# A change to a kernel

A Trainium2 kernel in Tile. Each change is traced through the code before it is run; then its result is given, and at the end why.

## The inputs

From the reference program:

~~~python
D_MODEL = 1024
BATCH = 1
SEQ = 512
DEPTH = 2
DEC_BATCH = 1
DEC_SEQ = 256
PAST_LEN = 128
N_MIXERS = 2
N_FOURIER_LAYERS = (DEPTH + 1) // 2
N_GDN_LAYERS = DEPTH // 2
FNET_GROUP_DIM = 128
FNET_GROUPS = D_MODEL // FNET_GROUP_DIM
GDN_HEAD_DIM = 128
GDN_HEADS = D_MODEL // GDN_HEAD_DIM
GDN_QK_DIM = GDN_HEADS * GDN_HEAD_DIM
GDN_V_DIM = GDN_HEADS * GDN_HEAD_DIM
GDN_QKV_DIM = 2 * GDN_QK_DIM + GDN_V_DIM
GDN_PROJ_DIM = GDN_QKV_DIM + GDN_V_DIM + 4 * GDN_HEADS
CONV_K = 5
CHUNK = 64
FFN_DIM = ((8 * D_MODEL + 3 * 256 - 1) // (3 * 256)) * 256
EPS = 1e-6
kernel_name = 'hybrid_fnet_gdn_adaln_encoder'
_drawn_inputs = setup_inputs
def setup_inputs(seed: int = 0) -> dict:
    key = jax.random.key(seed)
    ks = jax.random.split(key, 24)
    D = D_MODEL
    def nrm(k, shape, scale):
        return jax.random.normal(k, shape, jnp.float32) * scale
    dt = jnp.exp(jax.random.uniform(ks[13], (N_GDN_LAYERS, 2, GDN_HEADS), jnp.float32,
                                    minval=math.log(1e-3), maxval=math.log(1e-1)))
    return {
        'x_prompt': nrm(ks[0], (BATCH, SEQ, D), 1.0),
        'x_sample': nrm(ks[1], (DEC_BATCH, DEC_SEQ, D), 1.0),
        'c_prompt': nrm(ks[2], (BATCH, D), 1.0),
        'c_sample': nrm(ks[3], (DEC_BATCH, D), 1.0),
        'ada_w': nrm(ks[4], (DEPTH, D, 6 * D), 0.5 * D ** -0.5),
        'ada_b': nrm(ks[5], (DEPTH, 6 * D), 0.02),
        'norm_mix_g': 1.0 + nrm(ks[6], (DEPTH, D), 0.02),
        'norm_ffn_g': 1.0 + nrm(ks[7], (DEPTH, D), 0.02),
        'fnet_w': nrm(ks[8], (N_FOURIER_LAYERS, D, D), D ** -0.5),
        'fnet_b': nrm(ks[9], (N_FOURIER_LAYERS, D), 0.02),
        'gdn_w_in': nrm(ks[10], (N_GDN_LAYERS, D, GDN_PROJ_DIM), D ** -0.5),
        'gdn_conv_w': nrm(ks[11], (N_GDN_LAYERS, CONV_K, GDN_QKV_DIM), CONV_K ** -0.5),
        'gdn_a_log': jnp.log(jax.random.uniform(ks[12], (N_GDN_LAYERS, 2, GDN_HEADS), jnp.float32,
                                                minval=1.0, maxval=16.0)),
        'gdn_dt_bias': dt + jnp.log(-jnp.expm1(-dt)),
        'gdn_norm_g': 1.0 + nrm(ks[14], (N_GDN_LAYERS, GDN_HEAD_DIM), 0.02),
        'gdn_w_out': nrm(ks[15], (N_GDN_LAYERS, GDN_V_DIM, D), GDN_V_DIM ** -0.5),
        'ffn_w_gu': nrm(ks[16], (DEPTH, D, 2 * FFN_DIM), D ** -0.5),
        'ffn_w_down': nrm(ks[17], (DEPTH, FFN_DIM, D), FFN_DIM ** -0.5),
        'final_ada_w': nrm(ks[18], (D, 2 * D), 0.5 * D ** -0.5),
        'final_ada_b': nrm(ks[19], (2 * D,), 0.02),
        'final_norm_g': 1.0 + nrm(ks[20], (D,), 0.02),
    }
def setup_inputs(seed=0):
    import zlib
    import numpy as np
    out = dict(_drawn_inputs(seed))
    spreads = {}
    factors = {'norm_mix_g': 7.861,
     'norm_ffn_g': 7.021,
     'fnet_b': 8.0,
     'gdn_norm_g': 25.971,
     'final_norm_g': 9.345,
     'final_ada_b': 2.966}
    for name, (base, spread) in spreads.items():
        noise = np.random.default_rng([zlib.crc32(name.encode()), seed]).standard_normal(out[name].shape)
        drawn = base * np.exp(spread * noise) if base else spread * noise
        out[name] = __import__('jax').numpy.asarray(drawn.astype(out[name].dtype))
    for name, factor in factors.items():
        out[name] = (out[name] * factor).astype(out[name].dtype)
    return out
~~~

## The kernel

This version passes the check below. Parts that the changes do not touch are left out, as marked.

~~~python
import heapq
import math
from contextlib import ExitStack
import numpy as np
import concourse.bass as bass
import concourse.tile as tile
from concourse import mybir
from concourse._compat import with_exitstack
F32 = mybir.dt.float32
F32R = mybir.dt.float32r
AF = mybir.ActivationFunctionType
ALU = mybir.AluOpType
AX = mybir.AxisListType
PSUM = bass.MemoryType.PSUM
DRAM = bass.MemoryType.DRAM
P = 128
D = 1024
KC = D // P
S0, S1 = 512, 256
T = S0 + S1
NT = T // P
SEGS = ((0, S0), (S0, S1))
FFN = 2816
HC = FFN // P
H = 8
EPS = 1e-6
PARTS = ((0, 5), (5, 5), (10, 4), (14, 4), (18, 4))
HT = T // 2
HK = KC // 2
NEV0, NEV1 = S0 // 4 + 1, S1 // 4 + 1
BASE = 16
AT1 = 4
AD = (2, 2)
LEVELS = (16, 32, 64)
UN = (P + 1) * P
LANES = NT * P // BASE
LSTEP = BASE * (P + 1)
NEGBIG = -1e30
HOPS = (1150.0, 1150.0, 1150.0, 1150.0, 1150.0, 1150.0, 1150.0, 2300.0)
PLACES = (16500.0, 19000.0, 24500.0, 27500.0, 33000.0)
SCAN = 35000.0
_TAB = {}
def _tables():
    cols = {}
    parts = []
    def add(name, a):
        cols[name] = (sum(p.shape[1] for p in parts), a.shape[1])
        parts.append(a.astype(np.float32))
# ... lines 49 to 79 left out
COLS = _TAB["cols"]
FCOLS = _TAB["fcols"]
GCOLS = _TAB["n"] - FCOLS
# ... lines 83 to 87 left out
):
    nc = tc.nc
    V, A_, G = nc.vector, nc.scalar, nc.gpsimd
    const = ctx.enter_context(tc.tile_pool(name="const", reuse_waits="tile", bufs=1))
    hpool = ctx.enter_context(tc.tile_pool(name="hpool", reuse_waits="tile", bufs=1))
    dram = ctx.enter_context(tc.tile_pool(name="dram", reuse_waits="tile", bufs=1, space=DRAM))
    ident = const.tile([P, P], F32, name="ident")
    nc.sync.dma_start(ident, ident_d)
    ones = const.tile([P, P], F32, name="ones")
    V.memset(ones, 1.0)
    eps = const.tile([P, 1], F32, name="eps")
    V.memset(eps, EPS)
    lnq = const.tile([P, 1], F32, name="lnq")
    V.memset(lnq, -0.5 * math.log(P))
    def mm(out, lhsT, rhs, start=True, stop=True, **kw):
        return nc.tensor.matmul(out, lhsT, rhs, start=start, stop=stop, **kw)
    def ln_exp_tables(after):
        with tc.issue_after(after.ins):
            return nc.scalar.preload_act_table_set("natural_log_exp_and_others")
    weights = {}
    def weight_pools(stack, stg, parts):
        for name, bufs in (("stg", stg), ("wh", parts), ("wl", parts)):
            weights[name] = stack.enter_context(tc.tile_pool(name="w" + name, reuse_waits="tile", bufs=bufs))
    def split_w(src):
        n = src.shape[1]
        wh = weights["wh"].tile([P, HK, P], F32R, name="wh")
        wl = weights["wl"].tile([P, HK, P], F32R, name="wl")
        with tc.high_priority():
            A_.copy(wh[:, :n], src)
            V.tensor_tensor(wl[:, :n], src, wh[:, :n].bitcast(F32), ALU.subtract)
        return wh, wl
    def fetch(w2d, k0, kc, m0):
        stg = weights["stg"].tile([P, KC, P], F32, name="stg")
        if m0 is None:
            nc.sync.dma_start(stg, w2d[k0 * P : (k0 + 1) * P, :].rearrange("p (k n) -> p k n", n=P))
        else:
            nc.sync.dma_start(stg[:, :kc, :], w2d[k0 * P : (k0 + kc) * P, m0 : m0 + P].rearrange("(k p) n -> p k n", p=P))
        return stg
    def load_block(w2d, k0, kc, m0):
        stg = fetch(w2d, k0, kc, m0)
        ah, al = [], []
        step = kc if kc <= HK else (kc + 1) // 2
        for a in range(0, kc, step):
            n = min(step, kc - a)
            wh, wl = split_w(stg[:, a : a + n])
            ah += [wh[:, k] for k in range(n)]
            al += [wl[:, k] for k in range(n)]
        return ah, al
    def bank(pool, g=None):
        if pool.name == "ppr1":
            return pool.tile([P, SEGS[g][1]], F32, name=f"pr{g}", bufs=2 - g)
        return pool.tile([P, 512], F32, name="pr")
    def passes(ps, w, ah, al, first=True, **kw):
        kc = len(ah)
        for k in range(kc):
            for n, (a, b) in enumerate(((w[0], ah), (w[0], al), (w[1], ah))):
                last = mm(ps, a[k], b[k], start=(first and k == 0 and n == 0), stop=(k == kc - 1 and n == 2), **kw)
            yield last
    def product(pool, w, ah, al, kc, tick=None):
        out = []
        for g, (lo, ln) in enumerate(SEGS):
            ps = bank(pool, g)[:, :ln]
            for last in passes(ps, w, [a[:, lo : lo + ln] for a in ah[:kc]], [a[:, lo : lo + ln] for a in al[:kc]]):
                if tick:
                    tick(ln * 3 * 0.421, last)
            out.append(ps)
        return out
    def split_to(ah, al, src, eng=None):
        A_.copy(ah, src)
        (eng or V).tensor_tensor(al, src, ah.bitcast(F32), ALU.subtract)
    hh = [hpool.tile([P, T], F32R, name=f"hh{c}") for c in range(KC)]
    hl = [hpool.tile([P, T], F32R, name=f"hl{c}") for c in range(KC)]
    modT = const.tile([P, 14, KC, 2], F32, name="modT")
    biasT = const.tile([P, 14 * KC], F32, name="biasT")
    gT = const.tile([P, 50], F32, name="gT")
    cwT = const.tile([P, 120], F32, name="cwT")
    csT = const.tile([P, KC, 32], F32, name="csT")
    amod = const.tile([P, 5, KC, 2], F32, name="amod")
    def setup(ps_sm, wk):
        c16 = wk.tile([16, P], F32, name="c16")
# ... lines 168 to 170 left out
        rows = wk.tile([P, P], F32, name="rows")
        nc.scalar.dma_start(rows[0:96, :], ada_b.rearrange("l (s p) -> (l s) p", p=P))
        nc.scalar.dma_start(rows[96:112, :], final_ada_b.rearrange("(s p) -> s p", p=P))
        rows2 = wk.tile([P, P], F32, name="rows2")
# ... lines 175 to 179 left out
        rows3 = wk.tile([P, P], F32, name="rows3")
        nc.scalar.dma_start(rows3[0:120, :], gdn_conv_w.rearrange("l d (s p) -> (l d s) p", p=P))
        V.memset(csT, 0.0)
        pt = ps_sm.tile([P, 512], F32, name="sm")
# ... lines 184 to 186 left out
    def setup_rows(ps_sm, rows, rows2, rows3):
        pt = ps_sm.tile([P, 512], F32, name="sm")
        nc.tensor.transpose(pt[:, 16 : 16 + 112], rows[:112, :], ident[:112, :112])
        nc.tensor.transpose(pt[:, 128 : 128 + 49], rows2[:49, :], ident[:49, :49])
        nc.tensor.transpose(pt[:, 256 : 256 + 120], rows3[:120, :], ident[:120, :120])
        V.tensor_copy(biasT, pt[:, 16 : 16 + 112])
        V.tensor_copy(gT[:, :49], pt[:, 128 : 128 + 49])
        V.tensor_copy(cwT, pt[:, 256 : 256 + 120])
    def ada_steps(s, ps_sm, apool, cuts):
        w2d, c0 = (ada_w[s // 6], (s % 6) * D) if s < 12 else (final_ada_w, (s - 12) * D)
        ps = ps_sm.tile([P, 512], F32, name="sm")
        step = D // cuts
        for k in range(KC):
            for u in range(cuts):
                at = apool.tile([P, step], F32, name="at")
# ... lines 202 to 207 left out
        av = weights["av"].tile([P, 256], F32, name="av")
        V.tensor_copy(av, ps[:, 0:256])
        yield
        pt = ps_sm.tile([P, 512], F32, name="sm")
# ... lines 212 to 220 left out
    def ada(*args):
        for s in args[0]:
            yield from ada_steps(s, *args[1:])
    def advance(gen, n=1000):
        for _ in range(n):
            if next(gen, gen) is gen:
                break
    SH, SC = (0, 3, 6, 9, 12), (1, 4, 7, 10, 13)
    GATE = (2, 5, 8, 11)
    GOFF = (0, 16, 8, 24, 32)
    def make_amod(n):
        V.scalar_tensor_tensor(amod[:, n], modT[:, SC[n]], 1.0,
                               gT[:, GOFF[n] : GOFF[n] + KC].unsqueeze(2).to_broadcast([P, KC, 2]), ALU.add, ALU.mult)
    def rms_scale(xs, psp, sqs, load, pairs=False):
        parts = []
        for c in range(KC):
# ... lines 237 to 244 left out
        rs = sqs()
        if load:
            ins = ln_exp_tables(ins)
        for g, (lo, ln) in enumerate(SEGS):
# ... lines 249 to 254 left out
        return rs
    def modulated(n, c, x, rs, t):
        for g, (lo, ln) in enumerate(SEGS):
            V.scalar_tensor_tensor(t[:, lo : lo + ln], x[:, lo : lo + ln], amod[:, n, c, g : g + 1], rs[:, lo : lo + ln],
                                   ALU.mult, ALU.mult)
        return t
    def norm_h(n, xs, psp, wk, load=True):
        make_amod(n)
        rs = rms_scale(xs, psp, lambda: wk.tile([P, T], F32, name="sq", bufs=4), load)
        for c in range(KC):
            t = modulated(n, c, xs[c], rs, wk.tile([P, T], F32, name="nt", bufs=2))
            for g, (lo, ln) in enumerate(SEGS):
                sh = modT[:, SH[n], c, g : g + 1]
                A_.activation(hh[c][:, lo : lo + ln], t[:, lo : lo + ln], AF.Identity, bias=sh)
                V.scalar_tensor_tensor(hl[c][:, lo : lo + ln], t[:, lo : lo + ln], sh, hh[c][:, lo : lo + ln].bitcast(F32),
                                       ALU.add, ALU.subtract)
    def norm_blocks(n, xs, psp, wk, ext, load=True, pairs=False):
        def scratch():
            return wk.tile([P, T], F32R, name="g").bitcast(F32)
        make_amod(n)
        rs = rms_scale(xs, psp, scratch, load, pairs)
        eh = hh + [ext.tile([P, T], F32R, name=f"eh{i}") for i in range(6)]
        el = hl + [ext.tile([P, T], F32R, name=f"el{i}") for i in range(6)]
        lo, hi = slice(0, HT), slice(HT, T)
        ts = []
        for c in range(HK):
            ts.append([])
            for b in range(2):
                t = modulated(n, c + b * HK, xs[c + b * HK], rs, scratch())
                ts[c].append(t)
                for g, (a, ln) in enumerate(SEGS):
                    A_.activation(t[:, a : a + ln], t[:, a : a + ln], AF.Identity, bias=modT[:, SH[n], c + b * HK, g : g + 1])
                if b == 0:
                    u, v = 12 + c // 2, slice((c % 2) * HT, (c % 2 + 1) * HT)
                    split_to(eh[u][:, v], el[u][:, v], t[:, lo], G)
                else:
                    split_to(eh[c], el[c], t)
        for c in range(HK):
            ta, tb = ts[c]
            t12, t34 = scratch(), scratch()
            V.tensor_tensor(t12[:, lo], ta[:, hi], ta[:, lo], ALU.subtract)
            G.tensor_tensor(t34[:, lo], tb[:, hi], ta[:, hi], ALU.subtract)
            V.tensor_tensor(t12[:, hi], tb[:, hi], t12[:, lo], ALU.subtract)
            G.tensor_tensor(t34[:, hi], tb[:, lo], t12[:, hi], ALU.subtract)
            split_to(eh[4 + c], el[4 + c], t12)
            split_to(eh[8 + c], el[8 + c], t34)
        def half(o, s):
            return [e[:, s] for e in eh[o : o + HK]], [e[:, s] for e in el[o : o + HK]]
        b11 = tuple([e[12 + c // 2][:, (c % 2) * HT : (c % 2 + 1) * HT] for c in range(HK)] for e in (eh, el))
        return {1: b11, 2: half(0, lo), 3: half(0, hi), 5: half(4, lo), 6: half(4, hi), 7: half(8, lo), 4: half(8, hi)}
    def gate_up(wgu, m, blocks, psp, wk):
        stg_g, stg_u = fetch(wgu, 0, KC, m * P), fetch(wgu, 0, KC, FFN + m * P)
        a11, a12, a21, a22 = stg_g[:, :HK], stg_g[:, HK:], stg_u[:, :HK], stg_u[:, HK:]
        def comb(eng, a, b, op):
            t = wk.tile([P, HK, P], F32, name="ws", bufs=4)
            with tc.high_priority():
                eng.tensor_tensor(t, a, b, op)
            return t
        s1 = comb(G, a21, a22, ALU.add)
        s3 = comb(G, a11, a21, ALU.subtract)
        left = {1: split_w(a11), 2: split_w(a12)}
        s2 = comb(V, s1, a11, ALU.subtract)
        left[6] = split_w(s2)
        left[7] = split_w(s3)
        left[5] = split_w(s1)
        left[4] = split_w(a22)
        left[3] = split_w(comb(V, a12, s2, ALU.subtract))
        def block(n, ps, first=True):
            wh, wl = left[n]
            for _ in passes(ps[:, :HT], ([wh[:, k] for k in range(HK)], [wl[:, k] for k in range(HK)]), *blocks[n], first, skip_group_check=True):
                pass
        def keep(ps, name):
            t = wk.tile([P, HT], F32, name=name)
            with tc.high_priority():
                A_.copy(t, ps[:, :HT])
            return t
        sg = wk.tile([P, T], F32, name="sg", bufs=2)
        up = wk.tile([P, T], F32, name="up")
        px, pw, py = bank(psp), bank(psp), bank(psp)
        block(1, px)
        m1 = keep(px, "m1")
        block(2, pw)
        V.tensor_tensor(sg[:, :HT], pw[:, :HT], m1, ALU.add)
        A_.activation(sg[:, :HT], sg[:, :HT], AF.Silu)
        block(6, px, False)
        u2 = keep(px, "u2")
        block(7, py)
        m7 = keep(py, "m7")
        block(5, px, False)
        u4 = keep(px, "u4")
        G.tensor_tensor(up[:, HT:], m7, u4, ALU.add)
        block(4, py, False)
        V.tensor_tensor(up[:, :HT], py[:, :HT], u2, ALU.add)
        block(3, px, False)
        silu = A_.activation(sg[:, HT:], px[:, :HT], AF.Silu)
        V.tensor_tensor(sg, sg, up, ALU.mult)
        return sg, silu
    def residual(x, ps, gate, m):
        for g, (lo, ln) in enumerate(SEGS):
            V.scalar_tensor_tensor(x[:, lo : lo + ln], ps[g], modT[:, gate, m, g : g + 1], x[:, lo : lo + ln],
                                   ALU.mult, ALU.add)
    def ffn(l, blocks, xs, psp, wk, gt, between=None, last=None, done=None):
        for c0, cn in PARTS:
            gh, gl = [], []
            for i in range(cn):
                sg, silu = gate_up(ffn_w_gu[l], c0 + i, blocks, psp, wk)
                ah, al = gt.tile([P, T], F32R, name="g"), gt.tile([P, T], F32R, name="g")
                split_to(ah, al, sg)
                gh.append(ah)
                gl.append(al)
                if between:
                    between(AD[0])
            if last and c0 + cn == HC:
                last(silu)
            for m in range(KC):
                po = product(psp, load_block(ffn_w_down[l], c0, cn, m * P), gh, gl, cn)
                residual(xs[m], po, GATE[2 * l + 1], m)
                if between:
                    between(AD[1])
                if done and c0 + cn == HC:
                    done(m)
    xd = dram.tile([KC, P, T], F32, name="xd")
    with ExitStack() as l0:
        weight_pools(l0, 3, 5)
        xpool = l0.enter_context(tc.tile_pool(name="xpool0", reuse_waits="tile", bufs=1))
        xs = [xpool.tile([P, T], F32, name=f"x{c}") for c in range(KC)]
        psm = l0.enter_context(tc.tile_pool(name="psm0", reuse_waits="tile", bufs=2, space=PSUM))
        weights["av"] = l0.enter_context(tc.tile_pool(name="avp", reuse_waits="tile", bufs=1))
        ap0 = l0.enter_context(ExitStack())
        apool = ap0.enter_context(tc.tile_pool(name="apool", reuse_waits="tile", bufs=4))
        with ExitStack() as fs:
            pbig = fs.enter_context(tc.tile_pool(name="pbig0", reuse_waits="tile", bufs=3, space=PSUM))
            fp = fs.enter_context(tc.tile_pool(name="fp", reuse_waits="tile", bufs=1))
            wk = fs.enter_context(tc.tile_pool(name="fwk", reuse_waits="tile", bufs=2))
            ld, *rows = setup(psm, wk)
            pairs = ((0, 2), (1, 3), (4, 5))
            xt = [fp.tile([P, D], F32, name="xt", bufs=8) for j in range(NT)]
            ftab = fp.tile([P, FCOLS], F32, name="ftab")
# ... lines 393 to 397 left out
            even = [fp.tile([P, D], F32, name=f"even{i}") for i in range(3)]
            odd = [fp.tile([P, D], F32, name=f"odd{i}") for i in range(3)]
            for i, (a, b) in enumerate(pairs):
                ss = wk.tile([P, 2], F32, name="ss")
                with tc.issue_after(ld.ins):
                    for n, j in enumerate((a, b)):
                        junk = wk.tile([P, D], F32, name="junk", bufs=1)
# ... lines 405 to 407 left out
                xb = wk.tile([P, D], F32, name="junk", bufs=1)
# ... lines 409 to 411 left out
            NC, NS = S0 // 2 + S1 // 2 + 2, S0 // 2 + S1 // 2 - 2
            pcs = []
            for c in range(KC):
                pt = pbig.tile([P, 1024], F32, name="big")
# ... lines 416 to 422 left out
            for c in range(KC):
                pcs.append(fp.tile([P, NC + NS], F32, name="xt", bufs=8))
                ps = pbig.tile([P, 1024], F32, name="big")
# ... lines 426 to 441 left out
            shs = fp.tile([P, KC, 2], F32, name="shs")
# ... lines 443 to 445 left out
            for c in range(KC):
# ... lines 447 to 452 left out
                pf = pbig.tile([P, 1024], F32, name="big")
# ... lines 454 to 457 left out
                cs_ = wk.tile([P, NC + NS], F32, name="cs_")
                A_.copy(cs_[:, NC:], pf[:, 512 : 512 + NS])
                A_.copy(cs_[:, :NC], pf[:, :NC])
                mx = wk.tile([P, T], F32, name="mx")
# ... lines 462 to 471 left out
        with ExitStack() as fs:
            fp = fs.enter_context(tc.tile_pool(name="fp2", reuse_waits="tile", bufs=1))
            ppr = fs.enter_context(tc.tile_pool(name="ppr0", reuse_waits="tile", bufs=6, space=PSUM))
            advance(ada((2,), psm, apool, 1))
            steps = ada((4, 3), psm, apool, 1)
            gb = fp.tile([P, KC, 2], F32, name="gb")
            V.tensor_tensor(gb, modT[:, 2], gT[:, 40:48].unsqueeze(2).to_broadcast([P, KC, 2]), ALU.mult)
            for m in range(KC):
                po = product(ppr, load_block(fnet_w[0], 0, KC, m * P), hh, hl, KC)
                for g, (lo, ln) in enumerate(SEGS):
                    A_.activation(xs[m][:, lo : lo + ln], xs[m][:, lo : lo + ln], AF.Identity, bias=gb[:, m, g : g + 1])
                residual(xs[m], po, 2, m)
                advance(steps, 3)
        ap0.close()
        with ExitStack() as fs:
            apool = fs.enter_context(tc.tile_pool(name="apool1", reuse_waits="tile", bufs=AT1))
            wk = fs.enter_context(tc.tile_pool(name="wk0", reuse_waits="tile", bufs=1))
            gt = fs.enter_context(tc.tile_pool(name="gt0", reuse_waits="tile", bufs=10))
            ext = fs.enter_context(tc.tile_pool(name="ext0", reuse_waits="tile", bufs=1))
            ppr = fs.enter_context(tc.tile_pool(name="ppr0b", reuse_waits="tile", bufs=6, space=PSUM))
            blocks = norm_blocks(1, xs, ppr, gt, ext)
            steps = ada((5, 7, 6, 8, 10, 9, 11, 13, 12), psm, apool, 2)
            ffn(0, blocks, xs, ppr, wk, gt, lambda n: advance(steps, n))
            advance(steps)
        with ExitStack() as fs:
            wk = fs.enter_context(tc.tile_pool(name="wk0n", reuse_waits="tile", bufs=1))
            ppr = fs.enter_context(tc.tile_pool(name="ppr0n", reuse_waits="tile", bufs=6, space=PSUM))
# ... lines 499 to 501 left out
    ogd = dram.tile([H, P, T], F32, name="ogd")
    xe = dram.tile([KC, P, T], F32, name="xe")
    gcd = dram.tile([NT * 16, P], F32, name="gcd")
    with ExitStack() as gs:
        weight_pools(gs, 2, 4)
        ga = gs.enter_context(tc.tile_pool(name="ga", reuse_waits="tile", bufs=1))
        gp = gs.enter_context(tc.tile_pool(name="gp", reuse_waits="tile", bufs=1))
        dgp = gs.enter_context(tc.tile_pool(name="dgp", reuse_waits="tile", bufs=2, space=DRAM))
        psm = gs.enter_context(tc.tile_pool(name="psm1", reuse_waits="tile", bufs=3, space=PSUM))
        pax = gs.enter_context(tc.tile_pool(name="pax1", reuse_waits="tile", bufs=2, space=PSUM))
        ppr = gs.enter_context(tc.tile_pool(name="ppr1", reuse_waits="tile", bufs=1, space=PSUM))
        win = gdn_w_in[0]
        gtab = gp.tile([P, GCOLS], F32, name="gtab")
        nc.sync.dma_start(gtab, tab_d[:, FCOLS:])
        def mask(name, n=1):
            o, w = COLS[name]
            o -= FCOLS
            m = gtab[:, o : o + w]
            return m if n == 1 else m.unsqueeze(1).to_broadcast([P, n, w])
        def work(name="wa", bufs=2):
            return ga.tile([P, T + 2], F32, name=name, bufs=bufs)
        al = gp.tile([P, 16], F32, name="al")
        nc.sync.dma_start(al, gdn_a_log[0].rearrange("a h -> (a h)").partition_broadcast(P))
        dtb = gp.tile([P, 16], F32, name="dtb")
# ... lines 526 to 530 left out
        for g, (lo, ln) in enumerate(SEGS):
            A_.copy(abT[:, lo : lo + ln], pab[g])
        abk = gp.tile([P, NT, 32], F32, name="uu")
        for j in range(NT):
            pt = psm.tile([P, 512], F32, name="sm")
# ... lines 536 to 538 left out
        lg = gp.tile([P, NT, 32], F32, name="rl")
        A_.activation(lg, abk, AF.Abs)
        A_.activation(lg, lg, AF.Exp, scale=-1.0)
        A_.activation(lg, lg, AF.Ln, bias=1.0)
        gg = gp.tile([P, NT, 16], F32, name="tmp")
        V.scalar_tensor_tensor(gg, abk[:, :, 0:16], 0.0, lg[:, :, 0:16], ALU.max, ALU.add)
        V.scalar_tensor_tensor(gg, gg, -1.0, al.unsqueeze(1).to_broadcast([P, NT, 16]), ALU.mult, ALU.mult)
        ngml = gp.tile([P, NT, 16], F32, name="ngml")
        V.scalar_tensor_tensor(ngml, abk[:, :, 16:32], 0.0, lg[:, :, 16:32], ALU.min, ALU.subtract)
        gc = gp.tile([P, NT, 16], F32, name="gc")
        pt = psm.tile([P, 512], F32, name="sm")
# ... lines 550 to 555 left out
        tot = gp.tile([P, NT, 16], F32, name="tot")
        V.tensor_copy(tot, pt[:, 96:192].rearrange("p (t h) -> p t h", h=16))
        kds = gp.tile([P, NT, 16], F32, name="kds")
# ... lines 559 to 561 left out
        neg = gp.tile([P, NT, 16], F32, name="neg")
        A_.activation(neg, gc, AF.Exp)
        V.tensor_scalar(neg, neg, -1.0, None, ALU.mult)
        pt = psm.tile([P, 512], F32, name="sm")
        nc.tensor.transpose(pt[:96, :P], gc.rearrange("p t h -> p (t h)"), ident)
        gcr = gp.tile([96, P], F32, name="xx", bufs=4)
# ... lines 568 to 570 left out
        def dram_full(t):
            return bass.AP(t.tensor, t.offset, [[P, P], [UN, NT], [1, P]])
        def dram_lanes(t):
            return bass.AP(t.tensor, t.offset, [[LSTEP, LANES], [P, BASE], [1, BASE]])
        solved = [dgp.tile([NT * UN], F32, name=f"solved{i}", bufs=1) for i in range(2)]
# ... lines 576 to 580 left out
        eye16 = gtab[:LANES, o16 : o16 + BASE * BASE]
        def silu_factor(e, src, eng):
            eng.tensor_scalar(e, src, -44.0, None, ALU.max)
            A_.activation(e, e, AF.Exp, scale=-1.0)
            A_.activation(e, e, AF.Ln, bias=1.0)
            A_.activation(e, e, AF.Exp, scale=-1.0)
        line = {"now": 0.0, "n": 0, "due": []}
        scanned = set()
        def at_time(t, fn):
            line["n"] += 1
            heapq.heappush(line["due"], (t, line["n"], fn))
        def run_next():
            t, _, fn = heapq.heappop(line["due"])
            with tc.issue_after(line["ins"]):
                fn()
        def tick(ns, ins):
            line["ins"] = ins.ins
            line["now"] += ns
            while line["due"] and line["due"][0][0] <= line["now"]:
                run_next()
        def drain():
            while line["due"]:
                line["now"] = max(line["now"], line["due"][0][0])
                run_next()
        def run(gen):
            def step():
                wait = next(gen, None)
                if wait is not None:
                    at_time(line["now"] + wait, step)
            return step
        pad = ga.tile([P, T + 6], F32, name="pad")
# ... lines 612 to 614 left out
        def conv_block(h, which, pool, tag, bufs):
# ... lines 616 to 629 left out
            out = pool.tile([P, T], F32, name=tag, bufs=bufs)
# ... lines 631 to 633 left out
        def feat_norm(src, scale, bias, pool, sq, rs):
            A_.activation(sq, src, AF.Square)
            for lo, ln in SEGS:
                ps = pool.tile([P, 512], F32, name="ax" if pool is pax else "sm")
                mm(ps[:, :ln], ones, sq[:, lo : lo + ln])
                A_.activation(rs[:, lo : lo + ln], ps[:, :ln], AF.Ln, bias=eps, scale=scale)
            A_.activation(rs, rs, AF.Exp, scale=-0.5, bias=bias)
            return rs
        def tiles6(ap):
            return ap.rearrange("p (t i) -> p t i", i=P)
        NB = 3
        def pairwise(lhs, rhs, done, transpose=False):
            for b0 in range(0, NT, NB):
                pt = pax.tile([P, 512], F32, name="ax")
                for i in range(NB):
                    sl = slice((b0 + i) * P, (b0 + i + 1) * P)
                    o = pt[:, i * P : (i + 1) * P]
                    if transpose:
                        nc.tensor.transpose(o, lhs[:, sl], ident)
                    else:
                        mm(o, lhs[:, sl], rhs[:, sl])
                done(b0, tiles6(pt[:, : NB * P]))
        def token_major(src, name):
            out = gp.tile([P, NT, P], F32, name=name, bufs=2)
            pairwise(src, None, lambda b0, ps: A_.copy(out[:, b0 : b0 + NB], ps), transpose=True)
            return out
        def both(ap, n=NT):
            return ap.unsqueeze(1).to_broadcast([P, 2, n, P])
        def prepare(h):
            def col(t, d, j):
                return t[:, j, d * 8 + h : d * 8 + h + 1]
            pm = gp.tile([P, 2, NT, P], F32, name="pm", bufs=2)
            for d in range(2):
                nc.sync.dma_start(pm[:, d], gcd_v[h, d].partition_broadcast(P))
            base = line["now"]
            kT = conv_block(h, 1, gp, "kT", 2)
            qd = gp.tile([P, 2, NT, P], F32, name="qd", bufs=2)
            A_.activation(qd, pm, AF.Exp)
            for d in range(2):
                G.affine_select(pm[:, d], pm[:, d], pattern=[[0, NT], [1 - 2 * d, P]], compare_op=ALU.is_ge, fill=NEGBIG,
                                base=0, channel_multiplier=2 * d - 1)
                for j in range(NT):
                    A_.activation(pm[:, d, j], pm[:, d, j], AF.Exp, bias=col(ngml, d, j))
            at = gp.tile([P, NT, P], F32, name="at", bufs=2)
            V.tensor_tensor(at, pm[:, 0], pm[:, 1], ALU.add)
            out = {"pm": pm, "qd": qd, "at": at, "kT": kT}
            def norm_k():
                rs = feat_norm(kT, 1.0, 0.0, pax, work()[:, :T], work("we")[:, :T])
                V.tensor_tensor(kT, kT, rs, ALU.mult)
            def chunk_kk():
                pairwise(kT, kT, lambda b0, ps: V.tensor_tensor(at[:, b0 : b0 + NB], ps, at[:, b0 : b0 + NB], ALU.mult))
                atd = dgp.tile([NT * UN], F32, name="atd")
                nc.sync.dma_start(dram_full(atd), at)
                out["cc"] = solve(h, atd)
                out["kk"] = token_major(kT, "kk")
            def norm_q():
                rs = feat_norm(qT, 1.0, lnq, pax, work()[:, :T], work("we")[:, :T])
                V.tensor_tensor(qT, qT, rs, ALU.mult)
                V.tensor_tensor(qd, qd, both(tiles6(qT)), ALU.mult)
            def chunk_kq():
                pairwise(kT, qT, lambda b0, ps: V.tensor_tensor(pm[:, :, b0 : b0 + NB], both(ps, NB), pm[:, :, b0 : b0 + NB], ALU.mult))
            def values():
                out["vk"] = token_major(vT, "vk")
            for t, fn in zip(PLACES, (norm_k, chunk_kk, norm_q, chunk_kq, values)):
                at_time(base + t, fn)
            at_time(base + SCAN, run(scan(h, out)))
            qT = conv_block(h, 0, ga, "qT", 1)
            vT = conv_block(h, 2, ga, "vT", 1)
            wb = load_block(win, 0, KC, 3 * D + h * P)
            pz = product(ppr, wb, hh, hl, KC, tick)
            e = work("we")[:, :T]
            zs = gp.tile([P, T], F32, name="zs", bufs=2)
            with tc.high_priority():
                for g, (lo, ln) in enumerate(SEGS):
                    A_.copy(zs[:, lo : lo + ln], pz[g])
            silu_factor(e, zs, G)
            V.tensor_tensor(zs, e, zs, ALU.mult)
            out["zs"] = zs
        def solve(h, atd):
            se = V
            uu = gp.tile([LANES, 2, BASE * BASE], F32, name="uu")
# ... lines 715 to 717 left out
            rl = gp.tile([LANES, 2, BASE * BASE], F32, name="rl")
            V.tensor_copy(rl, eye16.unsqueeze(1).to_broadcast([LANES, 2, BASE * BASE]))
            r4 = rl.rearrange("p d (a b) -> p d a b", b=BASE)
            tmp = gp.tile([LANES, BASE * BASE // 2], F32, name="tmp")
# ... lines 722 to 730 left out
            cc = gp.tile([P, NT, P], F32, name="cc", bufs=2)
            nc.sync.dma_start(cc, dram_full(solved[h % 2]))
            return cc
        def invert(h, at, cc):
            rr = gp.tile([P, 2, NT, P], F32, name="rr")
            halves = range(0, NT, NB)
            for lv in LEVELS:
                r1, r2, ps = {}, {}, {}
                for b0 in halves:
                    cm = cc[:, b0 : b0 + NB]
                    r1[b0] = gp.tile([P, NB, P], F32, name="r1", bufs=2)
                    r2[b0] = gp.tile([P, NB, P], F32, name="r2", bufs=2)
# ... lines 743 to 751 left out
                for b0 in halves:
                    pt = psm.tile([P, 512], F32, name="sm")
                    for i in range(NB):
                        nc.tensor.transpose(pt[:, i * P : (i + 1) * P], r1[b0][:, i], ident)
                    t1[b0] = gp.tile([P, NB, P], F32, name="t1", bufs=2)
# ... lines 757 to 759 left out
                for b0 in halves:
                    pt = psm.tile([P, 512], F32, name="sm")
                    for i in range(NB):
                        mm(pt[:, i * P : (i + 1) * P], at[:, b0 + i], t1[b0][:, i])
                    zz[b0] = gp.tile([P, NB, P], F32, name="r1", bufs=2)
                    V.tensor_tensor(zz[b0], tiles6(pt[:, : NB * P]), mask(f"L{lv}", NB), ALU.mult)
                yield HOPS[2]
                for b0 in halves:
                    cm = cc[:, b0 : b0 + NB]
                    pt = psm.tile([P, 512], F32, name="sm")
# ... lines 770 to 778 left out
        def scan(h, src):
            pm, qd, kT, kk = src["pm"], src["qd"], src["kT"], src["kk"]
            def col(t, d, j):
                return t[:, j, d * 8 + h : d * 8 + h + 1]
            rr = yield from invert(h, src["at"], src["cc"])
            vk, zs = src["vk"], src["zs"]
            st = gp.tile([P, 2, NT, P], F32, name="st")
            yy = gp.tile([P, 2, NT, P], F32, name="yy")
            orders = ((0, (0, 1, 2, 3)), (1, (3, 2, 1, 0)), (0, (4, 5)), (1, (5, 4)))
            for stp in range(4):
# ... lines 789 to 792 left out
                for d, od, j in live:
                    if stp == 0:
                        xx[d, j] = vk[:, j]
                    else:
                        pk = psm.tile([P, 512], F32, name="sm")
                        mm(pk[:, :P], kT[:, j * P : (j + 1) * P], st[:, d, j])
                        xx[d, j] = gp.tile([P, P], F32, name="xx", bufs=4)
                        V.scalar_tensor_tensor(xx[d, j], pk[:, :P], col(neg, d, j), vk[:, j], ALU.mult, ALU.add)
                yield HOPS[4]
                for d, od, j in live:
                    py = psm.tile([P, 512], F32, name="sm")
                    mm(py[:, :P], rr[:, d, j], xx[d, j])
                    if stp + 1 < len(od):
                        yk[d, j] = gp.tile([P, P], F32, name="yk", bufs=4)
# ... lines 807 to 810 left out
                for d, od, j in live:
# ... lines 812 to 814 left out
                    pu = psm.tile([P, 512], F32, name="sm")
# ... lines 816 to 822 left out
            ob = gp.tile([P, T], F32, name="ob")
            for b0 in range(0, NT, NB):
                po = psm.tile([P, 512], F32, name="sm")
# ... lines 826 to 835 left out
            sq = gp.tile([P, NT, P], F32, name="sqo").rearrange(flat)
            yield HOPS[7]
            rs = feat_norm(ob, 1.0 / P, 0.0, psm, sq, gp.tile([P, 2, NT, P], F32, name="rr")[:, 0].rearrange(flat))
            V.scalar_tensor_tensor(ob, ob, gT[:, 48:49], rs, ALU.mult, ALU.mult)
            V.tensor_tensor(zs, ob, zs, ALU.mult)
            nc.sync.dma_start(ogd[h], zs)
            scanned.add(h)
# ... lines 843 to 850 left out
        for m in range(KC):
            po = product(ppr, load_block(gdn_w_out[0], 0, H - 1, m * P), hh, hl, H - 1, tick)
            xm = work("we")[:, :T]
            nc.sync.dma_start(xm, xd[m])
            residual(xm, po, GATE[2], m)
            nc.sync.dma_start(xe[m], xm)
        drain()
    with ExitStack() as l1:
        weight_pools(l1, 3, 5)
        xpool = l1.enter_context(tc.tile_pool(name="xpool1", reuse_waits="tile", bufs=1))
        xs = [xpool.tile([P, T], F32, name=f"x{c}") for c in range(KC)]
        ppr = l1.enter_context(tc.tile_pool(name="ppr2", reuse_waits="tile", bufs=8, space=PSUM))
        for c in range(KC):
            nc.sync.dma_start(xs[c], xe[c])
        wk = l1.enter_context(tc.tile_pool(name="wk1", reuse_waits="tile", bufs=1))
        gt = l1.enter_context(tc.tile_pool(name="gt1", reuse_waits="tile", bufs=10))
        eps_ = l1.enter_context(ExitStack())
        ext = eps_.enter_context(tc.tile_pool(name="ext1", reuse_waits="tile", bufs=1))
        ob = gt.tile([P, T], F32R, name="g").bitcast(F32)
        nc.sync.dma_start(ob, ogd[H - 1])
        split_to(hh[H - 1], hl[H - 1], ob)
        wh, wl = load_block(gdn_w_out[0], H - 1, KC, None)
        for m in range(KC):
            po = product(ppr, (wh[m : m + 1], wl[m : m + 1]), hh[H - 1 :], hl[H - 1 :], 1)
            residual(xs[m], po, GATE[2], m)
        blocks = norm_blocks(3, xs, ppr, gt, ext, False, True)
        make_amod(4)
        end = {}
        def last(silu):
            eps_.close()
            fk = end["fk"] = l1.enter_context(tc.tile_pool(name="fk", reuse_waits="tile", bufs=1))
            end["load"] = ln_exp_tables(silu)
            shb = end["shb"] = fk.tile([P, 2, D], F32, name="shb")
# ... lines 884 to 889 left out
            end["y"] = [fk.tile([P, D], F32, name=f"y{j}") for j in range(NT)]
            end["acc"] = fk.tile([P, T], F32, name="acc")
        def finish(m):
            fk, y, acc = end["fk"], end["y"], end["acc"]
            dg = fk.tile([P, 2, P], F32, name="dg")
# ... lines 895 to 899 left out
            sq = acc if m == 0 else fk.tile([P, T], F32, name="sqf", bufs=2)
# ... lines 901 to 907 left out
        ps = bank(ppr)
        for j in range(NT):
            mm(ps[:, j : j + 1], acc[:, j * P : (j + 1) * P], ones[:, 0:1])
        rs = fk.tile([P, NT], F32, name="rsf")
# ... lines 912 to 922 left out
_INS = ['x_prompt', 'x_sample', 'c_prompt', 'c_sample', 'ada_w', 'ada_b', 'norm_mix_g', 'norm_ffn_g', 'fnet_w', 'fnet_b',
        'gdn_w_in', 'gdn_conv_w', 'gdn_a_log', 'gdn_dt_bias', 'gdn_norm_g', 'gdn_w_out', 'ffn_w_gu', 'ffn_w_down',
        'final_ada_w', 'final_ada_b', 'final_norm_g']
_OUTS = [((1, S0, D), 'float32'), ((1, S1, D), 'float32')]
def kernel(**inputs):
# ... lines 928 to 933 left out
    for name, a in host:
        arrays[f"in_{name}_dram"] = a
        args.append(nc.dram_tensor(f"in_{name}_dram", a.shape, mybir.dt.from_np(a.dtype), kind="ExternalInput").ap())
    for i, (shape, dtype) in enumerate(_OUTS):
        args.append(nc.dram_tensor(f"out_{i}_dram", shape, mybir.dt.from_np(np.dtype(dtype)), kind="ExternalOutput").ap())
# ... lines 939 to 943 left out
~~~

## The check

Each version is built for the chip and then run in the instruction-level simulator with its race detector on. The run must end, and the outputs must be finite and agree with the reference within bounds. A version can fail by a data race, a semaphore race, a deadlock, NaN or inf, wrong values, a read of memory that it has not written, or a refusal by the build. The simulator fills memory that was never written with NaN and refuses most reads of bytes that still belong to an earlier tile. Tile gives a tile its slot at its first write; tiles of one tag take their slots in the order in which the code first writes them, while other ready work may be reordered; a deadlock over slots is found when the kernel is built. The race detector takes semaphore waits and drains, with what follows from them, as order. Queue order serves between TensorE's matmuls and transposes, except in the row-tile case below; on another engine it does not order a compute instruction's write after an earlier compute instruction's read, whatever the distance. It also counts as data races, when nothing orders them, two engines on one PSUM bank and 32-partition quadrant, reads included; two matmuls from different row tiles of one tiling mode into one bank and quadrant; and two Pool instructions in which different Q7 cores both read or both write the same 16 partitions, the cores being counted from each operand's start partition. A wait on an engine's compute instruction covers its earlier compute instructions. Most reads of SBUF or PSUM bytes last written under another tensor's name are refused, padding included.

## Change 1, to the kernel above

~~~diff
--- before.py
+++ after.py
@@ -31,6 +31,9 @@
 BASE = 16
 AT1 = 4
 AD = (2, 2)
+WS = 3
+M7 = 2
+WP = 5
 LEVELS = (16, 32, 64)
 UN = (P + 1) * P
 LANES = NT * P // BASE
@@ -280,10 +283,12 @@
         for c in range(HK):
             ts.append([])
             for b in range(2):
-                t = modulated(n, c + b * HK, xs[c + b * HK], rs, scratch())
+                t, m = scratch(), c + b * HK
+                V.tensor_tensor(t, xs[m], rs, ALU.mult)
                 ts[c].append(t)
                 for g, (a, ln) in enumerate(SEGS):
-                    A_.activation(t[:, a : a + ln], t[:, a : a + ln], AF.Identity, bias=modT[:, SH[n], c + b * HK, g : g + 1])
+                    A_.activation(t[:, a : a + ln], t[:, a : a + ln], AF.Identity, bias=modT[:, SH[n], m, g : g + 1],
+                                  scale=amod[:, n, m, g : g + 1])
                 if b == 0:
                     u, v = 12 + c // 2, slice((c % 2) * HT, (c % 2 + 1) * HT)
                     split_to(eh[u][:, v], el[u][:, v], t[:, lo], G)
@@ -302,53 +307,71 @@
             return [e[:, s] for e in eh[o : o + HK]], [e[:, s] for e in el[o : o + HK]]
         b11 = tuple([e[12 + c // 2][:, (c % 2) * HT : (c % 2 + 1) * HT] for c in range(HK)] for e in (eh, el))
         return {1: b11, 2: half(0, lo), 3: half(0, hi), 5: half(4, lo), 6: half(4, hi), 7: half(8, lo), 4: half(8, hi)}
-    def gate_up(wgu, m, blocks, psp, wk):
-        stg_g, stg_u = fetch(wgu, 0, KC, m * P), fetch(wgu, 0, KC, FFN + m * P)
-        a11, a12, a21, a22 = stg_g[:, :HK], stg_g[:, HK:], stg_u[:, :HK], stg_u[:, HK:]
+    def gate_up(wgu, ms, blocks, psp, wk):
         def comb(eng, a, b, op):
-            t = wk.tile([P, HK, P], F32, name="ws", bufs=4)
+            t = wk.tile([P, HK, P], F32, name="ws", bufs=WS)
             with tc.high_priority():
                 eng.tensor_tensor(t, a, b, op)
             return t
-        s1 = comb(G, a21, a22, ALU.add)
-        s3 = comb(G, a11, a21, ALU.subtract)
-        left = {1: split_w(a11), 2: split_w(a12)}
-        s2 = comb(V, s1, a11, ALU.subtract)
-        left[6] = split_w(s2)
-        left[7] = split_w(s3)
-        left[5] = split_w(s1)
-        left[4] = split_w(a22)
-        left[3] = split_w(comb(V, a12, s2, ALU.subtract))
-        def block(n, ps, first=True):
-            wh, wl = left[n]
-            for _ in passes(ps[:, :HT], ([wh[:, k] for k in range(HK)], [wl[:, k] for k in range(HK)]), *blocks[n], first, skip_group_check=True):
+        def parts(src):
+            wh, wl = split_w(src)
+            return [wh[:, k] for k in range(HK)], [wl[:, k] for k in range(HK)]
+        def left(m):
+            stg_g, stg_u = fetch(wgu, 0, KC, m * P), fetch(wgu, 0, KC, FFN + m * P)
+            a11, a12, a21, a22 = stg_g[:, :HK], stg_g[:, HK:], stg_u[:, :HK], stg_u[:, HK:]
+            yield parts(a11)
+            yield parts(a12)
+            s1 = comb(G, a21, a22, ALU.add)
+            s3 = comb(G, a11, a21, ALU.subtract)
+            s2 = comb(V, s1, a11, ALU.subtract)
+            yield parts(s2)
+            yield parts(s3)
+            yield parts(s1)
+            yield parts(a22)
+            yield parts(comb(V, a12, s2, ALU.subtract))
+        def keep(dst, ps):
+            with tc.high_priority():
+                A_.copy(dst, ps[:, :HT])
+        def run(jobs):
+            gens = [passes(ps[:, :HT], w, *blocks[n], first, skip_group_check=True) for n, w, ps, first in jobs]
+            for _ in zip(*gens):
                 pass
-        def keep(ps, name):
-            t = wk.tile([P, HT], F32, name=name)
-            with tc.high_priority():
-                A_.copy(t, ps[:, :HT])
-            return t
-        sg = wk.tile([P, T], F32, name="sg", bufs=2)
-        up = wk.tile([P, T], F32, name="up")
-        px, pw, py = bank(psp), bank(psp), bank(psp)
-        block(1, px)
-        m1 = keep(px, "m1")
-        block(2, pw)
-        V.tensor_tensor(sg[:, :HT], pw[:, :HT], m1, ALU.add)
-        A_.activation(sg[:, :HT], sg[:, :HT], AF.Silu)
-        block(6, px, False)
-        u2 = keep(px, "u2")
-        block(7, py)
-        m7 = keep(py, "m7")
-        block(5, px, False)
-        u4 = keep(px, "u4")
-        G.tensor_tensor(up[:, HT:], m7, u4, ALU.add)
-        block(4, py, False)
-        V.tensor_tensor(up[:, :HT], py[:, :HT], u2, ALU.add)
-        block(3, px, False)
-        silu = A_.activation(sg[:, HT:], px[:, :HT], AF.Silu)
-        V.tensor_tensor(sg, sg, up, ALU.mult)
-        return sg, silu
+        def step(ns):
+            jobs = []
+            for n, ps, first, then in ns:
+                for i in each:
+                    jobs.append(((n, next(lefts[i]), ps[i], first), then, i))
+            jobs.sort(key=lambda job: job[2])
+            if len(ms) > 1 and ns[0][0] in (1, 6):
+                run([job[0] for job in jobs])
+                for _, then, i in jobs:
+                    then(i)
+            else:
+                for job, then, i in jobs:
+                    run([job])
+                    then(i)
+        each = range(len(ms))
+        lefts = [left(m) for m in ms]
+        sg = [wk.tile([P, T], F32, name="sg", bufs=2) for _ in ms]
+        up = [wk.tile([P, T], F32, name="up", bufs=2) for _ in ms]
+        m7 = [wk.tile([P, HT], F32, name="m7", bufs=M7) for _ in ms]
+        px, pw, py = ([bank(psp) for _ in ms] for _ in range(3))
+        silu = []
+        def gate1(i):
+            V.tensor_tensor(sg[i][:, :HT], pw[i][:, :HT], sg[i][:, :HT], ALU.add)
+            A_.activation(sg[i][:, :HT], sg[i][:, :HT], AF.Silu)
+        def gate2(i):
+            silu.append(A_.activation(sg[i][:, HT:], px[i][:, :HT], AF.Silu))
+            V.tensor_tensor(sg[i], sg[i], up[i], ALU.mult)
+        def up2(i):
+            keep(up[i][:, HT:], px[i])
+            G.tensor_tensor(up[i][:, HT:], m7[i], up[i][:, HT:], ALU.add)
+        step(((1, px, True, lambda i: keep(sg[i][:, :HT], px[i])), (2, pw, True, gate1)))
+        step(((6, px, False, lambda i: keep(up[i][:, :HT], px[i])), (7, py, True, lambda i: keep(m7[i], py[i]))))
+        step(((5, px, False, up2),
+              (4, py, False, lambda i: V.tensor_tensor(up[i][:, :HT], py[i][:, :HT], up[i][:, :HT], ALU.add))))
+        step(((3, px, False, gate2),))
+        return sg, silu[-1]
     def residual(x, ps, gate, m):
         for g, (lo, ln) in enumerate(SEGS):
             V.scalar_tensor_tensor(x[:, lo : lo + ln], ps[g], modT[:, gate, m, g : g + 1], x[:, lo : lo + ln],
@@ -356,8 +379,9 @@
     def ffn(l, blocks, xs, psp, wk, gt, between=None, last=None, done=None):
         for c0, cn in PARTS:
             gh, gl = [], []
-            for i in range(cn):
-                sg, silu = gate_up(ffn_w_gu[l], c0 + i, blocks, psp, wk)
+            for ms in [(0, 1), *((m,) for m in range(2, cn))] if c0 == 0 else [(c0 + i,) for i in range(cn)]:
+              sgs, silu = gate_up(ffn_w_gu[l], ms, blocks, psp, wk)
+              for sg in sgs:
                 ah, al = gt.tile([P, T], F32R, name="g"), gt.tile([P, T], F32R, name="g")
                 split_to(ah, al, sg)
                 gh.append(ah)
@@ -375,7 +399,7 @@
                     done(m)
     xd = dram.tile([KC, P, T], F32, name="xd")
     with ExitStack() as l0:
-        weight_pools(l0, 3, 5)
+        weight_pools(l0, 3, WP)
         xpool = l0.enter_context(tc.tile_pool(name="xpool0", reuse_waits="tile", bufs=1))
         xs = [xpool.tile([P, T], F32, name=f"x{c}") for c in range(KC)]
         psm = l0.enter_context(tc.tile_pool(name="psm0", reuse_waits="tile", bufs=2, space=PSUM))
@@ -838,7 +862,10 @@
             rs = feat_norm(ob, 1.0 / P, 0.0, psm, sq, gp.tile([P, 2, NT, P], F32, name="rr")[:, 0].rearrange(flat))
             V.scalar_tensor_tensor(ob, ob, gT[:, 48:49], rs, ALU.mult, ALU.mult)
             V.tensor_tensor(zs, ob, zs, ALU.mult)
-            nc.sync.dma_start(ogd[h], zs)
+            if h < H - 1:
+                nc.sync.dma_start(ogd[h], zs)
+            else:
+                split_to(hh[h], hl[h], zs)
             scanned.add(h)
         for h in range(H):
             prepare(h)
@@ -856,7 +883,7 @@
             nc.sync.dma_start(xe[m], xm)
         drain()
     with ExitStack() as l1:
-        weight_pools(l1, 3, 5)
+        weight_pools(l1, 3, WP)
         xpool = l1.enter_context(tc.tile_pool(name="xpool1", reuse_waits="tile", bufs=1))
         xs = [xpool.tile([P, T], F32, name=f"x{c}") for c in range(KC)]
         ppr = l1.enter_context(tc.tile_pool(name="ppr2", reuse_waits="tile", bufs=8, space=PSUM))
@@ -866,9 +893,6 @@
         gt = l1.enter_context(tc.tile_pool(name="gt1", reuse_waits="tile", bufs=10))
         eps_ = l1.enter_context(ExitStack())
         ext = eps_.enter_context(tc.tile_pool(name="ext1", reuse_waits="tile", bufs=1))
-        ob = gt.tile([P, T], F32R, name="g").bitcast(F32)
-        nc.sync.dma_start(ob, ogd[H - 1])
-        split_to(hh[H - 1], hl[H - 1], ob)
         wh, wl = load_block(gdn_w_out[0], H - 1, KC, None)
         for m in range(KC):
             po = product(ppr, (wh[m : m + 1], wl[m : m + 1]), hh[H - 1 :], hl[H - 1 :], 1)
~~~

### Trace

1. Hunks in order.
- Constants: `WS = 3`, `M7 = 2`, `WP = 5`.
- `norm_blocks`: `modulated` gives way to `V.tensor_tensor(t, xs[m], rs, ALU.mult)`, and ScalarE applies `scale=amod[...]` with the bias.
- `gate_up`: takes `ms`, one or two column blocks. Weight parts come from generators `left(m)`. Tags touched are `stg`, `wh`, `wl`, `ws`, `sg`, `up`, `m7`, plus two each of px, pw and py when paired.
- `ffn`: part 0 is called with `(0, 1)`, then (2,), (3,), (4,); other parts use single blocks.
- `weight_pools(l0, 3, WP)`: values unchanged, so `stg` has 3 slots and `wh`/`wl` have 5.
- `scan`: head 7 goes through `split_to(hh[h], hl[h], zs)` instead of DRAM.
- l1: same pool counts; the load of `ogd[H - 1]` and its split are removed.

2. Does the ScalarE affine keep the values? Before: x * amod * rs, then + sh. Now it is x * rs, then `Identity(scale * t + bias)`, with scale and bias both [P, 1] columns of F32 SBUF tiles. The Trainium skill's ScalarE page allows per-partition pointer operands for both. `make_amod(n)` writes `amod[:, n]` earlier in the same function. The segments of t cover 0..768. The algebra is the same up to rounding.

3. Do the PSUM banks suffice? In layer 0, `psm0` has 2 and `ppr0b` has 6. The pair uses px0, px1, pw0, pw1, py0, py1, exactly 6. The sum is 8 banks, and single calls take 3. It fits.

4. Does `zip(*gens)` drop a matmul? Each `passes` yields 4 times (HK = 4), after its three matmuls. On the fifth round the first generator ends and zip stops; the second has already issued its twelve. All matmuls are emitted. The interleaved jobs are px0/px1/pw0/pw1 in step one and px0/px1/py0/py1 in step two, which are different banks, so one group's start does not clear another's bits.

5. Space in `wk0`, per partition. Before: ws 4*2048, sg 2*3072, up 3072, m1/u2/m7/u4 4*1536 = 23552 bytes. After: ws 6144, sg 6144, up 6144, m7 3072 = 21504. It shrinks.

6. Can the pair obtain its `wh` slots in step one? `step(((1, ...), (2, ...)))` runs n outside and i inside. `next(lefts[0])` does two fetches and `parts(a11_0)`; `next(lefts[1])` does two fetches and `parts(a11_1)`; then a12_0 and a12_1. That makes four `wh` slots of 5, which is enough.

7. And the `stg` slots in the same step? `fetch` first-writes in the order g0, u0, g1, u1: four tiles against 3 slots. u1 needs one of the other three to be released. Last readers by the code:
- g0: `comb(V, a12, s2)` of block 0, the seventh item, consumed in the last `step(((3, px, False, gate2),))`.
- u0: `parts(a22)` of block 0, in the step for n = 5, 4.
- g1: its own seventh item, later still.
The a11_1 and a12_1 splits need only g1, so step one itself can run with u1 still absent. The question is whether a release can come without u1.

8. Run step two, n = 6. `next(lefts[0])` emits s1_0, s3_0, s2_0 and the split of s2_0. `next(lefts[1])` emits s1_1, s3_1, s2_1 and the split of s2_1. Then n = 7 gives the splits of s3_0 and s3_1. Step three gives splits s1_0, s1_1, a22_0, a22_1. Step four gives x_0 = a12_0 - s2_0, then x_1.
First-write order for `ws`: s1_0, s3_0, s2_0, s1_1, s3_1, s2_1, x_0, x_1.
For `wh`: a11_0, a11_1, a12_0, a12_1, s2_0, s2_1, s3_0, s3_1, s1_0, s1_1, a22_0, ...

9. Follow the three holders. s1_1 = `comb(G, a21, a22, ALU.add)` reads u1.
- Releasing g0 needs x_0, whose `ws` first write comes after s1_1, which reads u1.
- Releasing u0 needs the split of a22_0, whose `wh` write comes after that of s2_1, which reads s1_1, hence u1.
- Releasing g1 needs s3_1 = a11_1 - a21_1, which reads u1 directly.
Each way to free a `stg` slot for u1 requires u1. That is a cycle.

10. Could reordering of ready work break it? Tiles of one tag keep their first-write order, and the data dependences are fixed. `tc.high_priority()` changes priority only; it frees no slot.

11. An independent check on `ws` alone, with WS = 3. s1_0, s3_0, s2_0 fill the slots and s1_1 is the fourth. s1_0 is released after its split, whose `wh` write is ordered after s2_1. s3_0 is released after its split, also ordered after s2_1. s2_0 is released after x_0, which is after s1_1 in tag order. But s2_1 is computed from s1_1. So s1_1 waits on itself by all three routes, even if `stg` had more slots. The second cycle confirms the first.

12. Is the pair really reached? `PARTS[0]` is (0, 5), so `c0 == 0` and `ms` starts with (0, 1), in layer 0 at once. Both cycles are in the built program whatever the inputs.

13. Head 7's split: its scan is queued at base + 35000, while the four projections of `prepare(7)` take about 4 * 768 * 8 * 3 * 0.421 ≈ 31000. The code's reads of `hh[7]` for the projections therefore precede the write, and Tile orders that write after them. The output products before `drain()` read only `hh[0..6]`. In l1, `hh[7]` and `hl[7]` come from the same hpool tiles, written by `drain()` at the latest. Lines 843 to 850 are left out and decide nothing here.

14. Weighing: the affine, the banks, the zip, the space and the head 7 handover close. The slot cycles in the first paired `gate_up` are certain on every schedule and would be met when slots are assigned, before any value is computed. The forecast is a deadlock over slots found by the build.

Verdict before the run: it deadlocks (chance of passing: 3 in 100).

### Result

The version deadlocked.

~~~text
DeadlockException: Deadlock detected!
Tile stg_1578 (needed by I-1579, InstDMACopy from kernel.py::127) is waiting for a slot of tag 'stg' (without tag= or offset=, a tile's tag is its name) of pool 'wstg' (bufs=3); all of that tag's slots are held by stg_1568, stg_1570, stg_1576.
If the tiles on a line above must be live at the same time, raise bufs= for their tag or give some of them another tag.
  line 963, in kernel: with tile.TileContext(nc) as tc:
~~~

## Trying a fix

Steps 7 to 9 found it: stg_1578 is u1, and the holders stg_1568, stg_1570 and stg_1576 are g0, u0 and g1. Step 11's `ws` cycle needs mending too, in emission order, since a fourth `stg` costs 4096 bytes.

~~~diff
--- before.py
+++ after.py
@@ -32,5 +32,5 @@
 AT1 = 4
 AD = (2, 2)
-WS = 3
+WS = 4
 M7 = 2
 WP = 5
@@ -318,16 +318,21 @@
             return [wh[:, k] for k in range(HK)], [wl[:, k] for k in range(HK)]
         def left(m):
-            stg_g, stg_u = fetch(wgu, 0, KC, m * P), fetch(wgu, 0, KC, FFN + m * P)
-            a11, a12, a21, a22 = stg_g[:, :HK], stg_g[:, HK:], stg_u[:, :HK], stg_u[:, HK:]
+            stg_g = fetch(wgu, 0, KC, m * P)
+            a11, a12 = stg_g[:, :HK], stg_g[:, HK:]
             yield parts(a11)
             yield parts(a12)
+            stg_u = fetch(wgu, 0, KC, FFN + m * P)
+            a21, a22 = stg_u[:, :HK], stg_u[:, HK:]
             s1 = comb(G, a21, a22, ALU.add)
-            s3 = comb(G, a11, a21, ALU.subtract)
+            w3 = parts(comb(G, a11, a21, ALU.subtract))
             s2 = comb(V, s1, a11, ALU.subtract)
-            yield parts(s2)
-            yield parts(s3)
+            w2 = parts(s2)
+            with tc.high_priority():
+                V.tensor_tensor(s2, a12, s2, ALU.subtract)
+            yield w2
+            yield w3
             yield parts(s1)
             yield parts(a22)
-            yield parts(comb(V, a12, s2, ALU.subtract))
+            yield parts(s2)
         def keep(dst, ps):
             with tc.high_priority():
@@ -339,8 +344,7 @@
         def step(ns):
             jobs = []
-            for n, ps, first, then in ns:
-                for i in each:
+            for i in each:
+                for n, ps, first, then in ns:
                     jobs.append(((n, next(lefts[i]), ps[i], first), then, i))
-            jobs.sort(key=lambda job: job[2])
             if len(ms) > 1 and ns[0][0] in (1, 6):
                 run([job[0] for job in jobs])
~~~

g0 is released before u1 is fetched. Block 0 keeps two `ws` tiles; block 1 adds s1_1, then s3_1, whose split frees a slot for s2_1: four suffice. At most four of five `wh` and `wl` tiles are live. `wk0` returns to 23552 bytes, the size that fitted. The in-place s2 follows its split under Tile's ordering. A fault hidden in the head 7 handover or the left-out lines is the main risk. Chance of passing: 85 in 100.

The patched version passed the check.

The run confirms that the patch cures the fault: the build finds a slot for every tile, and the version passes in the simulator (the patched version was not run on a chip); both layers take it through `gate_up`. The pairing stays. Given up are, in code order, the fetch of `stg_u` ahead of the first splits, with u1 now waiting until g0 is free, and the 2048 bytes that `WS = 3` had saved. `WS = 4`, the later fetch and the in-place write were not tested apart.

## Why change 1 failed

Two rules from the stated check and the slot allocator decide it: tiles of one tag are first written in code order, and a slot comes free only after its tile's last use, here a read. Before the change, `gate_up` took one block per call: its two `stg` tiles fitted three slots and its four `ws` tiles fitted `bufs=4`, so no `stg` or `ws` tile had to wait for another of the same call.

On a chip. The build stops while the instructions are being ordered, so no program exists and nothing reaches a chip.

The trace in hindsight. The forecast was right, and steps 7 to 9 decided it. The recounts hold for the failing version: 23552 bytes in `wk0` before it and 21504 after, 2 + 6 = 8 banks, about 31000 for the four projections.

Step 11's second cycle, `ws` with three slots and s1_1 fourth, follows from the code, but the message does not report it and it was not run alone. In the patched version it is gone: there are four slots, s3 is split before s2 is written, and the last combination reuses s2's tile.

Step 13 rests partly on the left-out `conv_block` and lines 843 to 850. The build stopped before values existed, but the patched version keeps the affine, the zip, the banks and the head 7 handover and passes, so those doubts close for the simulator.

To carry over. When a change interleaves or reorders code that allocates from shared tags, write out the first-write order of every such tag over all of that code and compare it with `bufs`. Then check whether each holder's last use depends on the tile that is waiting, directly or through the order of its own or another tag.
